# A change to a kernel

A Trainium2 kernel in Tile for eight cores. Each change is traced through the code before it is run; then its result is given, and at the end why.

## The inputs

From the reference program:

~~~python
D_MODEL = 2048
BATCH = 1
SEQ = 256
DEPTH = 2
HEAD_DIM = 64
BLOCK = 128
GROUP_WIDTH = D_MODEL // 4
MIX_WIDTH = 4 * GROUP_WIDTH
ROPE_THETA = 10000.0
NEG_INF = -1e30
LN_EPS = 1e-5
RMS_EPS = 1e-5
A_HEADS = GROUP_WIDTH // HEAD_DIM
A_KV_HEADS = 2
SWA_WINDOW = 128
B_HEADS = GROUP_WIDTH // (2 * HEAD_DIM)
B_VDIM = 2 * HEAD_DIM
C_HEADS = GROUP_WIDTH // HEAD_DIM
DILATION_PAIRS = ((128, 1), (512, 4), (2048, 16))
D_HEADS = GROUP_WIDTH // HEAD_DIM
IDX_HEADS = 8
IDX_DIM = 64
DSA_TOPK_MAX = 256
PEER_HEADS = 8
PEER_TOPK = 16
N_KEYS = 128
N_EXPERTS = N_KEYS * N_KEYS
PEER_QDIM = 256
PEER_HALF = PEER_QDIM // 2
PEER_BLOCK = 128
ALPHA = (2 * DEPTH) ** 0.25
BETA = (8 * DEPTH) ** -0.25
VALUE_SLOTS = (2, 5, 8, 11)
IN_WIDTH = sum(IN_SPLITS)
kernel_name = 'hybrid_headgroup_swa_diff_dilated_dsa_peer_deepnorm'
_drawn_inputs = setup_float32
def setup_float32(seed: int = 0) -> dict:
    key = jax.random.key(0)
    ks = jax.random.split(key, 14)
    f = jnp.float32
    offsets = np.concatenate([[0], np.cumsum(IN_SPLITS)])
    col_scale = np.ones((IN_WIDTH,), np.float32)
    for slot in VALUE_SLOTS:
        col_scale[offsets[slot]:offsets[slot + 1]] = BETA
    x = jax.random.normal(ks[0], (BATCH, SEQ, D_MODEL), f)
    w_in = jax.random.normal(ks[1], (DEPTH, D_MODEL, IN_WIDTH), f) * (D_MODEL ** -0.5) * jnp.asarray(col_scale)
    attn_sinks = 0.5 * jax.random.normal(ks[2], (DEPTH, A_HEADS), f)
    diff_lambda = 0.1 * jax.random.normal(ks[3], (DEPTH, 4, HEAD_DIM), f)
    diff_norm_g = 1.0 + 0.02 * jax.random.normal(ks[4], (DEPTH, B_VDIM), f)
    w_out = jax.random.normal(ks[5], (DEPTH, MIX_WIDTH, D_MODEL), f) * (MIX_WIDTH ** -0.5) * BETA
    ln1_g = 1.0 + 0.02 * jax.random.normal(ks[6], (DEPTH, D_MODEL), f)
    ln1_b = 0.02 * jax.random.normal(ks[7], (DEPTH, D_MODEL), f)
    peer_wq = jax.random.normal(ks[8], (DEPTH, D_MODEL, PEER_HEADS * PEER_QDIM), f) * (D_MODEL ** -0.5)
    peer_keys = jax.random.normal(ks[9], (DEPTH, PEER_HEADS, 2, N_KEYS, PEER_HALF), f) * (PEER_HALF ** -0.5)
    peer_u = jax.random.normal(ks[10], (DEPTH, N_EXPERTS, D_MODEL), f) * (D_MODEL ** -0.5)
    peer_v = jax.random.normal(ks[11], (DEPTH, N_EXPERTS, D_MODEL), f) * BETA * (PEER_HEADS ** -0.5)
    ln2_g = 1.0 + 0.02 * jax.random.normal(ks[12], (DEPTH, D_MODEL), f)
    ln2_b = 0.02 * jax.random.normal(ks[13], (DEPTH, D_MODEL), f)
    return {'x': x, 'w_in': w_in, 'attn_sinks': attn_sinks, 'diff_lambda': diff_lambda,
            'diff_norm_g': diff_norm_g, 'w_out': w_out, 'ln1_g': ln1_g, 'ln1_b': ln1_b,
            'peer_wq': peer_wq, 'peer_keys': peer_keys, 'peer_u': peer_u, 'peer_v': peer_v,
            'ln2_g': ln2_g, 'ln2_b': ln2_b}
def setup_float32(seed=0):
    import zlib
    import numpy as np
    out = dict(_drawn_inputs(seed))
    spreads = {}
    factors = {'attn_sinks': 8.0, 'diff_lambda': 5.29, 'diff_norm_g': 7.636}
    for name, (base, spread) in spreads.items():
        noise = np.random.default_rng([zlib.crc32(name.encode()), seed]).standard_normal(out[name].shape)
        drawn = base * np.exp(spread * noise) if base else spread * noise
        out[name] = __import__('jax').numpy.asarray(drawn.astype(out[name].dtype))
    for name, factor in factors.items():
        out[name] = (out[name] * factor).astype(out[name].dtype)
    return out
def setup_inputs():
    return {k: jnp.asarray(v).astype(jnp.bfloat16) for k, v in setup_float32(0).items()}
~~~

## The kernel

This version passes the check below. Parts that the changes do not touch are left out, as marked.

~~~python
import math
import ml_dtypes
import numpy as np
import concourse.bass as bass
from concourse import mybir
BF = mybir.dt.bfloat16
F32 = mybir.dt.float32
U32 = mybir.dt.uint32
AL = mybir.AluOpType
AF = mybir.ActivationFunctionType
AX = mybir.AxisListType
E = mybir.EngineType
GROUPS = [list(range(8))]
DEPTH = 2
ALPHA = (2 * DEPTH) ** 0.25
EPS = 1e-5
NEG = -1e30
MARK = -3e38
SCALE = 0.125
OFF = dict(aq=0, ak=512, av=640, bq=768, bk=1280, bv=1792, cq=2304, ck=2816, cv=3328,
           dq=3840, dk=4352, dv=4416, iq=4480, ik=4992, iw=5056)
TC = 16
def input_shard_spec():
    a = ("core_a", "core_b", "hbm")
    return {
        "peer_u": (None, a, None),
        "peer_v": (None, a, None),
        "peer_wq": (None, None, a),
        "peer_keys": (None, a, None, None, None),
    }
def _tables():
# ... lines 32 to 35 left out
    cos4, sin4 = np.tile(cos, (4, 1)), np.tile(sin, (4, 1))
# ... lines 37 to 52 left out
    iota = np.tile(np.arange(128)[None, :], (128, 1))
    iota16 = np.tile(np.arange(16)[None, :], (128, 1))
# ... lines 55 to 63 left out
def kernel(tc, ins, outs):
# ... lines 65 to 70 left out
    SYNC = mybir.DependencyInfo(mybir.DependencyClass.Sync, mybir.DependencyReason.DATA)
    from contextlib import ExitStack
    with ExitStack() as st:
# ... lines 74 to 78 left out
        banks = {k: [ps.tile([128, 512], F32, name=f"{k}{i}", tag=f"{k}{i}", bufs=1) for i in range(n)] for k, n in (("mm", 4), ("pa", 2), ("pb", 2))}
        turn = dict.fromkeys(banks, 0)
        def pst(name, tag, bufs, dt=F32):
            t = banks[tag][turn[tag] % bufs]
            turn[tag] += 1
            return t if dt == F32 else t[:].bitcast(dt)
        class Ring:
            def __init__(self, pool, bufs):
                self.pool, self.bufs, self.at = pool, bufs, {}
            def tile(self, shape, dt, name, bufs=None):
                n = bufs or self.bufs
                ts, i = self.at.get(name, ([], 0))
                if i < n:
                    ts.append(self.pool.tile(shape, dt, name=f"{name}_{i}", tag=f"{name}_{i}", bufs=1))
                self.at[name] = (ts, i + 1)
                return ts[i % n]
        def mm(name, dt=F32):
            return pst(name, "mm", 4, dt)
        def pa(name, dt=F32):
            return pst(name, "pa", 2, dt)
        def pb(name, dt=F32):
            return pst(name, "pb", 2, dt)
        ctab = cst.tile([128, table.shape[1]], BF, name="ctab_s")
        def C(k):
            return ctab[:, at[k][0]:at[k][1]]
        ident = C("ident")
        n0 = at["iota"][0]
        xt = [cst.tile([128, 8, 8, 32], BF, name=f"xt{h}") for h in range(2)]
        xrow = [wts.tile([128, 2048], BF, name=f"xrow{b}", tag="un", bufs=2) for b in range(2)]
        xown = wts.tile([32, 2048], BF, name="xown", tag="rcv1")
# ... lines 109 to 113 left out
        def big(dst, src, depth=3):
            i = nc.sync.dma_start(out=dst, in_=src)
            if gate[0] is not None:
                tc.add_manual_dep(i.ins, gate[0].ins.name, SYNC, reason="bulk load behind the exchange")
                gate[0] = None
            if len(chain) >= depth:
                tc.add_manual_dep(i.ins, chain[-depth].ins.name, SYNC, reason="bounded prefetch")
            chain.append(i)
        base = cst.tile([128, 1], F32, name="base")
        eps = cst.tile([128, 1], F32, name="eps")
        nc.vector.memset(eps[:], EPS)
        lnrow = cst.tile([128, 128], BF, name="lnrow")
        lnp = cst.tile([128, DEPTH, 4, 16], BF, name="lnp")
        sinks = cst.tile([128, DEPTH, 1], BF, name="sinks")
        lamr = cst.tile([128, DEPTH, 256], BF, name="lamr")
        sgrow = cst.tile([DEPTH, 64], BF, name="sgrow")
        def xk(m):
            return xt[m // 8][:, :, m % 8, :]
        def load_params():
            for l in range(DEPTH):
                for i, k in enumerate(("ln1_g", "ln1_b", "ln2_g", "ln2_b")):
                    r = (l * 4 + i) * 16
                    nc.scalar.dma_start(out=lnrow[r:r + 16, :], in_=ins[k][l].rearrange("(m p) -> m p", p=128))
                nc.gpsimd.dma_start(out=lamr[:, l, :], in_=ins["diff_lambda"][l].rearrange("a b -> (a b)").unsqueeze(0).to_broadcast([128, 256]))
        def load_own():
            for l in range(DEPTH):
                nc.sync.dma_start(out=sinks[:, l, :],
                                  in_=ins["attn_sinks"][l, bass.ds(pid, 1)].unsqueeze(0).to_broadcast([128, 1]))
                nc.sync.dma_start(out=sgrow[l:l + 1, :], in_=ins["diff_norm_g"][l, bass.ds((pid % 2) * 64, 64)].unsqueeze(0))
            nc.sync.dma_start(out=base[:], in_=bdram[bass.ds(pid, 1), :].rearrange("a p -> p a"))
        def load_win(l, defer=None):
            w = {k: wts.tile([128, 16, n], BF, name=f"w{k}", tag=f"w{k}")
                 for k, n in (("2", 128), ("3", 200), ("0", 128), ("1", 128), ("v", 256), ("4", 128), ("5", 128))}
            def ld(k, c, o, n):
                src = w_in[l, :, o:o + n] if isinstance(o, int) else w_in[l, :, bass.ds(o, n)]
                def go():
                    big(w[k][:, :, c:c + n], src.rearrange("(m p) c -> p m c", p=128))
                if defer is None:
                    go()
                else:
                    defer.append(go)
# ... lines 155 to 174 left out
        def load_wout(l):
            wo = wts.tile([128, 2, 2048], BF, name="wo", tag="wo")
            for j, hf, o in ((0, 0, 0), (0, 64, 1024), (1, 0, 512), (1, 64, 1536)):
                big(wo[hf:hf + 64, j, :], w_out[l, bass.ds(pid * 64 + o, 64), :])
            return wo
        def load_wq(l):
            wq = wts.tile([128, 16, 256], BF, name="wq", tag="wo")
            big(wq[:], ins["peer_wq"][l].rearrange("(m p) c -> p m c", p=128))
            return wq
        def load_un(l, j):
            if 2 <= j < 6:
                un = wts.tile([128, 2, 2048], BF, name="uns", tag="slab", bufs=8)
            else:
                un = wts.tile([128, 2, 2048], BF, name="un", tag="un", bufs=2)
            for a in range(2):
                i = 2 * j + a
                big(un[:, a, :], ins["peer_u"][l, i * 128:(i + 1) * 128, :])
            return un
        def load_v(l, s):
            v = wts.tile([128, 16, 256], BF, name="v", tag="slab", bufs=8)
            for a in range(2):
                big(v[:, 8 * a:8 * a + 8, :], ins["peer_v"][l, a * 1024:(a + 1) * 1024, s * 256:(s + 1) * 256].rearrange("(i p) d -> p i d", p=128))
            return v
        def all_gather(dst, src, pattern="R p f -> S p R f"):
            with tc.collective(replica_groups=GROUPS, shared_outs=[dst], sems=1) as cc:
                (recv,) = cc.sems
                inc = cc.remote_dma_broadcast_einops(dst, src, remote_sem=recv, repeat=pattern)
                cc.wait_inc(recv, inc, acquire=[dst])
        def exchange(dsts, srcs, **how):
            with tc.collective(replica_groups=GROUPS, shared_outs=dsts, sems=len(dsts)) as cc:
                sems = list(cc.sems)
                incs = [cc.remote_dma_broadcast_einops(d, a, remote_sem=r, **how) for d, a, r in zip(dsts, srcs, sems)]
                for d, r, n in zip(dsts, sems, incs):
                    cc.wait_inc(r, n, acquire=[d])
        def all_to_all(snd):
            rcv = [wts.tile([128, 8, 256], BF, name=f"rcv{h}", tag=f"rcv{h}") for h in range(2)]
            exchange([r[:] for r in rcv], [a[:].rearrange("p s m t -> p s (m t)") for a in snd], rearrange="R p S f -> S p R f")
            return rcv
        def send_tiles():
            return [wts.tile([128, 8, 8, 32], BF, name=f"snd{h}", tag=f"snd{h}") for h in range(2)]
# ... lines 215 to 217 left out
        xres = cst.tile([128, 16, 32], F32, name="xres")
# ... lines 219 to 230 left out
        ninv = cst.tile([128, 128], BF, name="ninv")
        nc.vector.tensor_scalar(out=ninv[:], in0=C("ones"), scalar1=1.0 / 2048, scalar2=None, op0=AL.mult)
        vinv = cst.tile([128, 128], BF, name="vinv")
        nc.vector.tensor_scalar(out=vinv[:], in0=C("ones"), scalar1=1.0 / 128, scalar2=None, op0=AL.mult)
        neglam = cst.tile([128, DEPTH], F32, name="neglam")
        sgain = cst.tile([64, DEPTH], F32, name="sgain")
        sinkf = cst.tile([128, DEPTH], F32, name="sinkf")
        nsink = cst.tile([128, DEPTH], F32, name="nsink")
        kts = [cst.tile([128, 2, 128], BF, name=f"kt{l}") for l in range(DEPTH)]
        def derive_scalars(S):
            for l in range(DEPTH):
                lam_init = 0.8 - 0.6 * math.exp(-0.3 * l)
                pr = ln.tile([128, 2, 64], F32, name="pr")
                lv = lamr[:, l, :].rearrange("p (a b c) -> p a b c", a=2, b=2)
                yield "DVE", 0.2
                nc.vector.tensor_tensor(out=pr[:], in0=lv[:, :, 0, :], in1=lv[:, :, 1, :], op=AL.mult)
                sm = ln.tile([128, 2], F32, name=f"sm{l}")
                yield "DVE", 0.2
# ... lines 249 to 255 left out
                nc.vector.tensor_copy(out=sinkf[:, l:l + 1], in_=sinks[:, l, :])
                nc.vector.tensor_scalar(out=nsink[:, l:l + 1], in0=sinks[:, l, :], scalar1=-1.0, scalar2=None, op0=AL.mult)
            S.sig("scalars")
        def derive_rows(S):
# ... lines 260 to 270 left out
            for l in range(DEPTH):
                yield "DVE", 0.1
                nc.vector.tensor_scalar(out=sgain[:, l:l + 1], in0=pt[0:64, 640 + l:641 + l], scalar1=0.2 + 0.6 * math.exp(-0.3 * l), scalar2=None, op0=AL.mult)
            S.rel("mm", slot)
            S.sig("rows")
# ... lines 276 to 285 left out
        knt = wts.tile([128, DEPTH, 2, 128], BF, name="knt", tag="rcv0")
        kns = [knt[:, l] for l in range(DEPTH)]
        def late_loads():
            nc.sync.dma_start(out=ctab[:, n0:], in_=cdram[:, n0:])
            for l in range(DEPTH):
                nc.sync.dma_start(out=kns[l], in_=ins["peer_keys"][l, 0].rearrange("s n c -> n s c"))
        blks = [(0, 0, 128), (1, 128, 256)]
        class Weave:
            def __init__(self, t0):
                self.free = {"PE": t0, "ACT": t0, "DVE": t0}
                self.ev, self.chains, self.now, self.closing = {}, [], t0, False
                self.slots = {"mm": 4, "pa": 2, "pb": 2, "rl": 3}
                self.taken = {k: 0 for k in self.slots}
                self.freed = {k: {} for k in self.slots}
            def add(self, gen, low=False):
                c = dict(g=gen, ready=self.now, low=low, need=None)
                self.chains.append(c)
                self.step(c)
            def step(self, c):
                try:
                    c["need"] = next(c["g"])
                except StopIteration:
                    self.chains.remove(c)
            def sig(self, key, extra=0.0):
                self.ev[key] = self.now + 0.15 + extra
            def take(self, tag):
                self.taken[tag] += 1
                return self.taken[tag] - 1
            def rel(self, tag, i):
                self.freed[tag][i] = self.now
            def start(self, c):
                n = c["need"]
                t = max(c["ready"], self.free[n[0]])
                if len(n) > 2 and n[2]:
                    i = self.taken[n[2]] - self.slots[n[2]]
                    if i >= 0:
                        if i not in self.freed[n[2]]:
                            return None
                        t = max(t, self.freed[n[2]][i] + 0.15)
                return t
            def run(self, until=None):
                while self.chains:
                    moved = False
                    for c in list(self.chains):
                        while c in self.chains and c["need"][0] in ("wait", "at"):
                            k, v = c["need"]
                            if k == "wait" and v not in self.ev:
                                break
                            c["ready"] = max(c["ready"], self.ev[v] if k == "wait" else v)
# ... lines 335 to 337 left out
                    for i, c in enumerate(self.chains):
                        if c["need"][0] != "wait":
                            t = self.start(c)
                            if t is not None:
                                cand.append((t, i, c))
                    if until is not None and not [c for c in self.chains if not c["low"]]:
                        return
                    if not cand:
# ... lines 346 to 363 left out
        def ut_slab(l, j, out, dve, hold, S=None, wide=False):
            un = pre.pop((l, j))
            ut = wts.tile([128, 16, 256], BF, name="ut", tag="slab", bufs=8)
            left = [4]
            def go():
                pre[(l, j + 6)] = load_un(l, j + 6)
            def evac(mq, pt, tag, slot):
                dst = ut[:, mq * 4:mq * 4 + 4, :].rearrange("p m e -> p (m e)")
                if dve and mq % 2:
                    yield "DVE", 0.6
                    nc.vector.tensor_copy(out=dst, in_=pt[:])
# ... lines 375 to 389 left out
            for mq in range(4):
                tag, mk = ("pa", pa) if mq % 2 or (S and not wide) else ("mm", mm)
                yield "PE", 0.6, tag
                slot = S.take(tag) if S else 0
# ... lines 394 to 402 left out
        def flush(inst):
            if held:
                gate[0] = inst
            while held:
                held.pop(0)()
        def slab(dve=True, hold=None, S=None, wide=False):
            if fills:
                yield from fills.pop(0)[1](dve, hold, S, wide)
        def fill(n, dve=True):
            for _ in range(n):
                for _ in slab(dve):
                    pass
        def queue_ut(l):
            out = []
            target[0] = l
            for j in range(6):
                if (l, j) not in pre:
                    pre[(l, j)] = load_un(l, j)
            for j in range(8):
                fills.append((j, lambda dve, hold, S, wide, j=j: ut_slab(l, j, out, dve, hold, S, wide)))
            return out
        def add_ln(rcv, l, which, last=False):
            S = Weave(0.0)
            z = [ln.tile([128, 8, 32], F32, name=f"z{h}") for h in range(2)]
            zz = [ln.tile([128, 8, 64], BF, name=f"zz{h}") for h in range(2)]
            sv = ln.tile([128, 3, 32], F32, name="sv")
            xo = [ln.tile([128, 8, 32], BF, name=f"xo{h}", bufs=2) for h in range(2)]
            ms = [slice(0, 8), slice(8, 16)]
            stp, ends = [], []
            def bt(a):
                return a.unsqueeze(1).to_broadcast([128, 8, 32])
            def bm(i, h):
                return lnp[:, l, 2 * which + i, ms[h]].unsqueeze(2).to_broadcast([128, 8, 32])
            def square(h):
                yield "ACT", 0.3
                nc.scalar.activation(out=zz[h][:, :, 32:64], in_=z[h][:], func=AF.Square)
                S.sig(f"sq{h}")
            def reduce(h):
# ... lines 441 to 446 left out
                nc.vector.scalar_tensor_tensor(out=z[h][:].rearrange("p m t -> p (m t)"), in0=xres[:, ms[h], :].rearrange("p m t -> p (m t)"),
                                               scalar=ALPHA, in1=zp[:, 0:256], op0=AL.mult, op1=AL.add)
                S.rel("mm", slot)
                S.add(square(h))
# ... lines 451 to 462 left out
            def scale():
                yield "ACT", 0.24
                nc.scalar.activation(out=sv[:, 2, :], in_=sv[:, 2, :], func=AF.Ln, bias=eps[:])
                yield "ACT", 0.24
                nc.scalar.activation(out=sv[:, 2, :], in_=sv[:, 2, :], func=AF.Exp, scale=-0.5)
                S.sig("rstd")
            def apply():
                yield "wait", "st1"
                yield "DVE", 0.5
                nc.vector.tensor_copy(out=sv[:, 0:2, :].rearrange("p a t -> p (a t)"), in_=stp[1][:, 0:64])
                nc.vector.tensor_tensor(out=sv[:, 2, :], in0=sv[:, 0, :], in1=sv[:, 0, :], op=AL.mult)
                nc.vector.tensor_tensor(out=sv[:, 2, :], in0=sv[:, 1, :], in1=sv[:, 2, :], op=AL.subtract)
                S.rel("mm", stp[0])
                S.add(scale())
                for h in range(2):
                    yield "DVE", 0.7
                    nc.vector.tensor_tensor(out=z[h][:], in0=z[h][:], in1=bt(sv[:, 0, :]), op=AL.subtract)
                    nc.vector.tensor_tensor(out=z[h][:], in0=z[h][:], in1=bm(0, h), op=AL.mult)
                yield "wait", "rstd"
                for h in range(2):
                    yield "DVE", 0.7
                    nc.vector.tensor_tensor(out=z[h][:], in0=z[h][:], in1=bt(sv[:, 2, :]), op=AL.mult)
                    nc.vector.tensor_tensor(out=xo[h][:], in0=z[h][:], in1=bm(1, h), op=AL.add)
                ends.append(S.now)
# ... lines 487 to 492 left out
            def slabs():
                while fills:
                    j = fills[0][0]
                    if (target[0], j) not in pre:
                        return
                    if S.now + 2.5 > (ends[0] + 3.8 if ends else 1e9):
                        return
                    yield from slab(True, True, S, True)
# ... lines 501 to 507 left out
        def attention(l, w, wo, wk):
            S = Weave(9.0 if l == 0 else 0.0)
            arrive = {"2": 11.4, "3": 15.9, "4": 21, "5": 25, "0": 28, "1": 31, "vb": 34, "va": 37} if l == 0 else {}
            rp = {}
            mt = [wk.tile([128, 256], BF, name=f"mt{i}", bufs=1) for i in range(2)]
            vd = wk.tile([128, 2, 64], BF, name="vd", bufs=1)
            vs = wk.tile([128, 2, 256], BF, name="vs", bufs=1)
            iw = wk.tile([128, 2, 8], F32, name="iw", bufs=1)
            nsel = wk.tile([128, 384], BF, name="nsel", bufs=1)
            iqa = wts.tile([128, 8, 256], BF, name="iqa", tag="iqa")
            dg = [wts.tile([128, 8, 128], BF, name=f"dg{b}", tag=f"snd{b}") for b in range(2)]
            xtc = wts.tile([128, 16, 8, 32], BF, name="xtc", tag="at")
            for h in range(2):
                nc.vector.tensor_copy(out=xtc[:, 8 * h:8 * h + 8], in_=xt[h][:].rearrange("p r m t -> p m r t"))
            def xc(m, b):
                return xtc[:, m, 4 * b:4 * b + 4, :].rearrange("p r t -> p (r t)")
            def finish(i, pp, slot):
                qb = wk.tile([128, 256], BF, name=f"qb{i}", bufs=1)
                r = wk.tile([128, 256], BF, name=f"rp{i}", bufs=1)
# ... lines 527 to 530 left out
                yield "DVE", 0.33
                nc.vector.tensor_tensor(out=r[:], in0=pp[:, 256:512], in1=C("sin"), op=AL.mult)
                S.rel("mm", slot)
                yield "DVE", 0.2
                nc.vector.tensor_tensor(out=qb[:], in0=qb[:], in1=C("cos"), op=AL.mult)
                yield "DVE", 0.2
                nc.vector.tensor_tensor(out=r[:], in0=qb[:], in1=r[:], op=AL.add)
# ... lines 538 to 542 left out
            def proj(i):
                wt = w[str(i)]
                if str(i) in arrive:
                    yield "at", arrive[str(i)]
                for q in range(4):
                    yield "PE", 0.8, "mm" if q == 0 else None
                    if q == 0:
                        slot, pp = S.take("mm"), mm("pp")
                    for m in range(4 * q, 4 * q + 4):
                        nc.tensor.matmul(pp[:, 0:256], lhsT=wt[:, m, 0:128], rhs=xk(m), start=(m == 0), stop=(m == 15))
                S.add(finish(i, pp, slot))
            def small_values():
                yield "PE", 0.8, "pb"
                slot, pv = S.take("pb"), pb("pv")
                for b in range(2):
                    if b:
                        yield "PE", 0.8
                    for m in range(16):
                        nc.tensor.matmul(pv[:, b * 72:b * 72 + 72], lhsT=xc(m, b), rhs=w["3"][:, m, 128:200], start=(m == 0), stop=(m == 15))
                S.add(small_finish(pv[:, 0:144].rearrange("p (b c) -> p b c", b=2), slot))
            def small_finish(pvv, slot):
                yield "DVE", 0.1
                nc.vector.tensor_scalar(out=iw[:], in0=pvv[:, :, 0:8], scalar1=SCALE * 8 ** -0.5, scalar2=None, op0=AL.mult)
                yield "ACT", 0.16
                nc.scalar.copy(out=vd[:], in_=pvv[:, :, 8:72])
                S.rel("pb", slot)
                S.sig("vd")
                S.add(diags(1))
                S.add(diags(0))
            def diags(b):
                for h in range(8):
                    if h % 3 == 2 or b == 0:
                        yield "ACT", 0.3
                        nc.scalar.activation(out=dg[b][:, h, :], in_=ident, func=AF.Copy, scale=iw[:, b, h:h + 1])
                    else:
                        yield "DVE", 0.17
                        nc.vector.tensor_scalar(out=dg[b][:, h, :], in0=ident, scalar1=iw[:, b, h:h + 1], scalar2=None, op0=AL.mult)
                S.sig(f"dg{b}")
            def values(key, c0):
                if key in arrive:
                    yield "at", arrive[key]
                for b in range(2):
                    for q in range(2):
                        yield "PE", 0.8, "mm" if b == q == 0 else None
                        if b == q == 0:
                            slot, pv = S.take("mm"), mm("pvs")
                        for m in range(8 * q, 8 * q + 8):
                            nc.tensor.matmul(pv[:, b * 128:(b + 1) * 128], lhsT=xc(m, b), rhs=w["v"][:, m, c0:c0 + 128], start=(m == 0), stop=(m == 15))
                S.add(values_finish(key, c0, pv, slot))
            def values_finish(key, c0, pv, slot):
                yield "ACT", 0.27
                nc.scalar.copy(out=vs[:, :, c0:c0 + 128], in_=pv[:, 0:256].rearrange("p (b c) -> p b c", b=2))
                S.rel("mm", slot)
                S.sig(key)
            def project():
                yield from proj(2)
                yield from proj(3)
                yield from small_values()
                S.add(index_scores(*blks[1]))
                for i in (4, 5, 0, 1):
                    yield from proj(i)
                yield from values("vb", 128)
                yield from values("va", 0)
            def index_scores(b, c0, nk):
                per = 512 // nk
                n = 8 // per
                yield "wait", "iqa"
                yield "wait", "rp3"
                yield "PE", 0.15, "mm"
                slot, sc = S.take("mm"), mm("scp")
                mark = nc.tensor.matmul(sc[:, 0:nk], lhsT=ident, rhs=C("causal")[:, c0:c0 + nk], start=True, stop=False)
                for i in range(n):
                    S.add(index_part(sc, b, nk, per, i, slot))
            def index_part(sc, b, nk, per, i, slot):
                yield "PE", 0.3, "pb"
                s1, rps = S.take("pb"), pb("rps")
                for j in range(per):
                    mi = nc.tensor.matmul(rps[:, j * nk:(j + 1) * nk], lhsT=iqa[64:128, per * i + j, b * 128:(b + 1) * 128], rhs=rp[3][64:128, 0:nk], start=True, stop=True)
                if b == 1 and i == 0:
                    flush(mi)
                    S.sig("flushed", 8.0)
# ... lines 624 to 627 left out
                s2, rl = S.take("rl"), wk.tile([128, 512], BF, name="rl", bufs=3)
# ... lines 629 to 646 left out
            def top64(sc, b, c0, nk, slot):
                wrk = wk.tile([128, nk], F32, name=f"wrk{b}", bufs=1)
                src = sc
                for r in range(8):
                    m8 = wk.tile([128, 8], F32, name=f"m8{b}", bufs=2)
# ... lines 652 to 658 left out
                yield "DVE", 0.2
                nc.vector.tensor_scalar(out=nsel[:, c0:c0 + nk], in0=wrk[:, 0:nk], scalar1=-2e38, scalar2=NEG, op0=AL.is_gt, op1=AL.mult)
                S.sig(f"sel{b}")
            def softmax(tg, qt, kt, r0, mask, out, extra=None, cnt=None, sink=False, sub=blks):
# ... lines 663 to 671 left out
                mx = wk.tile([128, 2], F32, name="mx" + tg, bufs=1)
# ... lines 673 to 675 left out
                ng = wk.tile([128, 2], F32, name="ng" + tg, bufs=1)
                bs = slice(sub[0][0], sub[-1][0] + 1)
                yield "DVE", 0.1
                if sink:
                    nc.vector.tensor_scalar(out=ng[:, bs], in0=mx[:, bs], scalar1=-SCALE, scalar2=nsink[:, l:l + 1], op0=AL.mult, op1=AL.min)
                else:
                    nc.vector.tensor_scalar(out=ng[:, bs], in0=mx[:, bs], scalar1=-SCALE, scalar2=None, op0=AL.mult)
                p = wk.tile([128, 384], BF, name="p" + tg, bufs=1)
                sm = wk.tile([128, 2], F32, name="smx" + tg, bufs=1)
# ... lines 685 to 689 left out
                if sink:
                    es = wk.tile([128, 2], F32, name="es", bufs=1)
                    yield "ACT", 0.19
                    nc.scalar.activation(out=es[:], in_=ng[:], func=AF.Exp, bias=sinkf[:, l:l + 1])
                if cnt is not None:
                    p2 = wk.tile([128, 384], BF, name="pc" + tg, bufs=1)
                    for b, c0, nk in sub:
                        yield "DVE", 0.05 + nk / 800
                        nc.vector.scalar_tensor_tensor(out=p2[:, c0:c0 + nk], in0=p[:, c0:c0 + nk], scalar=1.0, in1=cnt[:, c0:c0 + nk],
                                                       op0=AL.mult, op1=AL.mult, accum_out=sm[:, b:b + 1])
                    p = p2
                yield "DVE", 0.1 + (0.1 if sink else 0)
                if sink:
                    nc.vector.tensor_tensor(out=sm[:], in0=sm[:], in1=es[:], op=AL.add)
                rc = wk.tile([128, 2], F32, name="rc" + tg, bufs=1)
                nc.vector.reciprocal(out=rc[:, bs], in_=sm[:, bs])
                out.extend((p, rc))
            def norm(p, rc, sub=blks, act=False):
                for b, c0, nk in sub:
                    if act:
                        yield "ACT", 0.3
                        nc.scalar.activation(out=p[:, c0:c0 + nk], in_=p[:, c0:c0 + nk], func=AF.Copy, scale=rc[:, b:b + 1])
                        continue
                    yield "DVE", 0.18
                    nc.vector.tensor_scalar(out=p[:, c0:c0 + nk], in0=p[:, c0:c0 + nk], scalar1=rc[:, b:b + 1], scalar2=None, op0=AL.mult)
            def ptrans(p, tg, out, js=(0, 1, 2)):
                yield "PE", 0.1 * len(js), "pa"
                slot, pt = S.take("pa"), pa("ptp", BF)
                for j in js:
                    nc.tensor.transpose(pt[:, j * 128:(j + 1) * 128], p[:, j * 128:(j + 1) * 128], ident)
                t = wk.tile([128, 384], BF, name="pts" + tg, bufs=1)
                sl = slice(js[0] * 128, js[-1] * 128 + 128)
                yield "ACT", 0.06 + 0.1 * len(js)
                nc.scalar.copy(out=t[:, sl], in_=pt[:, sl])
                S.rel("pa", slot)
                out.append(t)
            def av(op, r0, nr, t, vv, v0, bb=(0, 1)):
                if 0 in bb:
                    nc.tensor.matmul(op[r0:r0 + nr, 0:128], lhsT=vv[:, 0, v0:v0 + nr], rhs=t[:, 0:128], start=True, stop=True)
                if 1 in bb:
                    nc.tensor.matmul(op[r0:r0 + nr, 128:256], lhsT=vv[:, 0, v0:v0 + nr], rhs=t[:, 128:256], start=True, stop=False)
                    nc.tensor.matmul(op[r0:r0 + nr, 128:256], lhsT=vv[:, 1, v0:v0 + nr], rhs=t[:, 256:384], start=False, stop=True)
            def chain_d(b):
# ... lines 733 to 742 left out
                av(op, 64, 64, ts[0], vd, 0, (b,))
                cs = slice(b * 128, (b + 1) * 128)
                yield "ACT", 0.2
                nc.scalar.copy(out=mt[1][64:128, cs], in_=op[64:128, cs])
# ... lines 747 to 766 left out
            def half_b(i):
# ... lines 768 to 772 left out
                if i == 2:
                    yield "wait", "scalars"
                    yield "DVE", 0.1
                    nc.vector.tensor_scalar(out=rc[:], in0=rc[:], scalar1=neglam[:, l:l + 1], scalar2=None, op0=AL.mult)
                else:
                    yield from norm(p, rc)
                S.sig(f"b{i}")
            def chain_b():
# ... lines 781 to 783 left out
                pd = wk.tile([128, 384], BF, name="pd", bufs=1)
                for b, c0, nk in blks:
                    yield "DVE", 0.05 + nk / 800
                    nc.vector.scalar_tensor_tensor(out=pd[:, c0:c0 + nk], in0=p2[:, c0:c0 + nk], scalar=r2[:, b:b + 1], in1=p1[:, c0:c0 + nk],
                                                   op0=AL.mult, op1=AL.add)
                ts = []
                yield from ptrans(pd, "b", ts)
                yield "wait", "vb"
                yield "PE", 0.4, "mm"
                slot, op = S.take("mm"), mm("opb")
                av(op, 0, 128, ts[0], vs, 128)
                sq = wk.tile([128, 256], BF, name="sq", bufs=1)
                yield "ACT", 0.27
                nc.scalar.activation(out=sq[:], in_=op[:, 0:256], func=AF.Square)
                yield "PE", 0.15
                nc.tensor.matmul(op[:, 256:512], lhsT=vinv[:], rhs=sq[:], start=True, stop=True)
                rs = wk.tile([64, 256], F32, name="rs", bufs=1)
                yield "ACT", 0.4
                nc.scalar.activation(out=rs[:], in_=op[0:64, 256:512], func=AF.Ln, bias=eps[0:64, :])
                yield "ACT", 0.4
                nc.scalar.activation(out=rs[:], in_=rs[:], func=AF.Exp, scale=-0.5)
                yield "wait", "rows"
                yield "DVE", 0.4
                nc.vector.scalar_tensor_tensor(out=mt[1][0:64, :], in0=op[0:64, 0:256], scalar=sgain[:, l:l + 1], in1=rs[:], op0=AL.mult, op1=AL.mult)
                S.rel("mm", slot)
                S.sig("mtb")
            snd = []
            def project_out():
                for k in ("mta", "mtc", "mtb"):
                    yield "wait", k
                def first(mp, yp):
                    def one(q, j):
                        cs = slice((2 * mp + j) * 128, (2 * mp + j + 1) * 128)
                        nc.tensor.matmul(yp[:, j * 256:(j + 1) * 256], lhsT=wo[0][:, q, cs], rhs=mt[q][:], start=(q == 0), stop=(q == 1))
                    one(0, 0)
                    return one
                for mp in range(8):
                    yield "PE", 0.17, "mm"
                    slot, yp = S.take("mm"), mm("yp")
                    S.add(out_rest(mp, first(mp, yp), yp, slot))
            def out_rest(mp, one, yp, slot):
                yield "wait", "mtd1"
                yield "wait", "mtd0"
                if mp:
                    yield "wait", f"yp{mp - 1}"
                else:
                    snd.extend(send_tiles())
                yield "PE", 0.5
                one(1, 0)
                one(0, 1)
                one(1, 1)
                S.sig(f"yp{mp}")
                dst = snd[mp // 4][:, :, 2 * (mp % 4):2 * (mp % 4) + 2, :].rearrange("p s m t -> p m s t")
                src = yp[:].rearrange("p (m s t) -> p m s t", m=2, s=8)
                if mp % 2:
                    yield "DVE", 0.6
                    nc.vector.tensor_copy(out=dst, in_=src)
                else:
                    yield "ACT", 0.48
                    nc.scalar.copy(out=dst, in_=src)
                S.rel("mm", slot)
            def slabs(n):
                yield "wait", "flushed"
                yield "at", 43.0 if l == 0 else 3.0
                for i in range(n):
                    if not fills or S.closing:
                        return
                    j = fills[0][0]
                    if l == 0:
                        yield "at", 43.0 + 3.3 * j
                    if j > 5:
                        yield "wait", f"slab{j - 6}" if l == 0 else "flushed"
                    yield from slab(True, None, S)
            for g in (project(), chain_d(1), chain_d(0), half_b(1), half_b(2), chain_b(),
                      chain_ac("a", 0, sink=True), chain_ac("c", 64, cnt=C("cnt")), project_out()):
                S.add(g)
            S.add(slabs(8), low=True)
            if l == 0:
                S.add(derive_scalars(S))
                S.add(derive_rows(S))
            else:
                S.sig("scalars")
                S.sig("rows")
            S.run(until=True)
            S.closing = True
            while S.chains:
                S.run()
            return all_to_all(snd)
        def peer(l, uts, wq, wk):
            qt = wk.tile([128, 2, 256], BF, name="qt", bufs=1)
            def qproj(s):
                qp = mm("qp")
                for m in range(16):
                    mi = nc.tensor.matmul(qp[:, 0:256], lhsT=wq[:, m, s * 128:(s + 1) * 128], rhs=xk(m), start=(m == 0), stop=(m == 15))
                    if s == 0 and m == 8:
                        flush(mi)
                        gate[0] = mi
                nc.scalar.copy(out=qt[:, s, :], in_=qp[:, 0:256])
            def top16(src, n, vals, idx):
                nc.vector.max(out=vals[:, 0:8], in_=src)
                wt = wk.tile([128, 256], F32, name="wrk")
                nc.vector.match_replace(out=wt[:, 0:n], in_to_replace=vals[:, 0:8], in_values=src, imm_value=MARK)
                nc.vector.max(out=vals[:, 8:16], in_=wt[:, 0:n])
                nc.vector.max_index(out=idx[:, 0:8], in_max=vals[:, 0:8], in_values=src)
                nc.vector.max_index(out=idx[:, 8:16], in_max=vals[:, 8:16], in_values=wt[:, 0:n])
            selas = {}
            io16 = C("iota16")
            ksd = {}
            def key_scores(b):
                sp = mm("ksp")
                for s in range(2):
                    nc.tensor.matmul(sp[:, s * 128:(s + 1) * 128], lhsT=qt[:, s, b * 128:(b + 1) * 128], rhs=kts[l][:, s, :], start=True, stop=True)
                ks = ksd[b] = wk.tile([128, 256], F32, name="ks")
                nc.scalar.copy(out=ks[:], in_=sp[:, 0:256])
            def select(b):
                ks = ksd[b]
                v16 = wk.tile([128, 2, 16], F32, name="v16")
                i16 = wk.tile([128, 2, 16], U32, name="i16")
                c16 = wk.tile([128, 16], F32, name="c16")
                p16 = wk.tile([128, 16], U32, name="p16")
                for s in range(2):
                    top16(ks[:, s * 128:(s + 1) * 128], 128, v16[:, s, :], i16[:, s, :])
                cd = wk.tile([128, 16, 16], F32, name="cd")
                nc.vector.tensor_tensor(out=cd[:], in0=v16[:, 0, :].unsqueeze(2).to_broadcast([128, 16, 16]),
                                        in1=v16[:, 1, :].unsqueeze(1).to_broadcast([128, 16, 16]), op=AL.add)
                top16(cd[:].rearrange("p a b -> p (a b)"), 256, c16, p16)
                ngc = wk.tile([128, 1], F32, name="ngc")
                nc.vector.tensor_scalar(out=ngc[:], in0=c16[:, 0:1], scalar1=-1.0, scalar2=None, op0=AL.mult)
                ge = wk.tile([128, 16], F32, name="ge")
                gs = wk.tile([128, 1], F32, name="gs")
                nc.scalar.activation(out=ge[:], in_=c16[:], func=AF.Exp, bias=ngc[:], accum_out=gs[:])
                selp = wk.tile([128, 3, 16], BF, name="selp")
                ib = wk.tile([128, 2, 16], BF, name="ib")
                nc.vector.tensor_copy(out=ib[:], in_=i16[:])
                ab = wk.tile([128, 2, 16], U32, name="ab")
                nc.vector.tensor_scalar(out=ab[:, 0], in0=p16[:], scalar1=4, scalar2=None, op0=AL.logical_shift_right)
                nc.vector.tensor_scalar(out=ab[:, 1], in0=p16[:], scalar1=15, scalar2=None, op0=AL.bitwise_and)
                abf = wk.tile([128, 2, 16], BF, name="abf")
                nc.vector.tensor_copy(out=abf[:], in_=ab[:])
                oh = wk.tile([128, 2, 16, 16], BF, name="oh16")
                nc.vector.tensor_tensor(out=oh[:].rearrange("p s k j -> p (s k) j"),
                                        in0=abf[:].rearrange("p s k -> p (s k)").unsqueeze(2).to_broadcast([128, 32, 16]),
                                        in1=io16.unsqueeze(1).to_broadcast([128, 32, 16]), op=AL.is_equal)
                nc.vector.tensor_tensor(out=oh[:], in0=oh[:], in1=ib[:].unsqueeze(2).to_broadcast([128, 2, 16, 16]), op=AL.mult)
                sx = wk.tile([128, 32], F32, name="sx")
                nc.vector.tensor_reduce(out=sx[:], in_=oh[:].rearrange("p s k j -> p (s k) j"), axis=AX.X, op=AL.add)
                nc.vector.tensor_copy(out=selp[:, 0:2].rearrange("p s k -> p (s k)"), in_=sx[:])
                gr = wk.tile([128, 1], F32, name="gr")
                nc.vector.reciprocal(out=gr[:], in_=gs[:])
                nc.vector.tensor_scalar(out=selp[:, 2, :], in0=ge[:], scalar1=gr[:], scalar2=None, op0=AL.mult)
                sela = selas[b] = wk.tile([128, 8, 48], BF, name="sela")
                all_gather(sela[:], selp[:].rearrange("p a k -> p (a k)"))
            hh = [wts.tile([128, 8, 256], BF, name=f"hh{q}", tag=f"rcv{q}") for q in range(2)]
            hps = {}
            def hidden(i):
                if i % 2 == 0:
                    if len(uts) <= i // 2:
                        fill(1, dve=False)
                    hps[0] = pa("hp")
                hp, a = hps[0], i % 2
                for m in range(16):
                    nc.tensor.matmul(hp[:, a * 256:(a + 1) * 256], lhsT=uts[i // 2][:, m, a * 128:(a + 1) * 128], rhs=xk(m), start=(m == 0), stop=(m == 15))
                if a:
                    nc.scalar.activation(out=hh[i // 8][:, i % 8 - 1:i % 8 + 1, :].rearrange("p i t -> p (i t)"), in_=hp[:], func=AF.Gelu)
                    vsl.append(load_v(l, i // 2))
                    more(1)
            at_ = wts.tile([128, 2, 16, 128], BF, name="at", tag="at")
            iot = C("iota").rearrange("p (a b) -> p a b", b=2)
            w1a = wts.tile([128, 2, 16, 128], BF, name="w1", tag="wo")
            sTs, gps, vsl, s2s = {}, {}, [], {}
            def stage_sel(b):
                sa = selas[b][:].rearrange("p r (a k) -> p a r k", a=3)
                sp = pb("selt", BF)
                for a in range(3):
                    stg = wk.tile([128, 8, 16], BF, name="stg", bufs=3)
                    nc.vector.tensor_copy(out=stg[:], in_=sa[:, a])
                    nc.tensor.transpose(sp[:, a * 128:(a + 1) * 128], stg[:].rearrange("p r k -> p (r k)"), ident)
                sT = sTs[b] = wk.tile([128, 3, 128], BF, name="sT")
                nc.vector.tensor_scalar(out=sT[:, 0, :], in0=sp[:, 0:128], scalar1=base[:], scalar2=None, op0=AL.subtract)
                nc.vector.tensor_copy(out=sT[:, 2, :], in_=sp[:, 256:384])
                s2 = s2s[b] = wk.tile([128, 128, 2], BF, name="s2")
                nc.vector.tensor_copy(out=s2[:], in_=sp[:, 128:256].unsqueeze(2).to_broadcast([128, 128, 2]))
            def weights(b):
                w1, sT = w1a[:, b], sTs[b]
                for i in range(16):
                    nc.vector.tensor_scalar(out=w1[:, i, :], in0=sT[:, 0, :], scalar1=float(i), scalar2=None, op0=AL.is_equal)
                nc.vector.tensor_tensor(out=w1, in0=w1, in1=sT[:, 2, :].unsqueeze(1).to_broadcast([128, 16, 128]), op=AL.mult)
            def gates(b, c):
                w1, sT = w1a[:, b], sTs[b]
                oh = wk.tile([128, TC, 64, 2], BF, name="oh", bufs=3)
                nc.vector.tensor_tensor(out=oh[:], in0=s2s[b][:, c * TC:(c + 1) * TC, :].unsqueeze(2).to_broadcast([128, TC, 64, 2]),
                                        in1=iot.unsqueeze(1).to_broadcast([128, TC, 64, 2]), op=AL.is_equal)
                if c % 2 == 0:
                    gps[0] = pb("gp")
                gp = gps[0]
                for t in range(TC):
                    tt = (c % 2) * TC + t
                    nc.tensor.matmul(gp[:, tt * 16:(tt + 1) * 16], lhsT=oh[:, t].rearrange("p a b -> p (a b)"), rhs=w1[:, :, c * TC + t], start=True, stop=True)
                if c % 2:
                    sl = slice((c - 1) * TC, (c + 1) * TC)
                    nc.scalar.copy(out=at_[:, b, :, sl], in_=gp[:].rearrange("p (t i) -> p i t", i=16))
            snd = send_tiles()
            def activate(b):
                for q in range(2):
                    isl = slice(8 * q, 8 * q + 8)
                    nc.vector.tensor_tensor(out=at_[:, b, isl, :], in0=at_[:, b, isl, :], in1=hh[q][:, :, b * 128:(b + 1) * 128], op=AL.mult)
            yps = {}
            def combine(b, m):
                if m % 4 == 0:
                    yps[0] = mm("yp")
                yp, k = yps[0], m % 4
                for i in range(16):
                    nc.tensor.matmul(yp[:, k * 128:(k + 1) * 128], lhsT=vsl[m // 2][:, i, (m % 2) * 128:(m % 2 + 1) * 128], rhs=at_[:, b, i, :], start=(i == 0), stop=(i == 15))
                if k == 3:
                    nc.scalar.copy(out=snd[m // 8][:, 4 * b:4 * b + 4, m % 8 - 3:m % 8 + 1, :].rearrange("p s m t -> p m s t"),
                                   in_=yp[:].rearrange("p (m s t) -> p m s t", m=4, s=4))
            def more(n):
                while n and later:
                    later.pop(0)()
                    n -= 1
            qproj(0)
            qproj(1)
            hidden(0)
            key_scores(0)
            key_scores(1)
            hidden(1)
            select(0)
            for i in range(2, 6):
                hidden(i)
            select(1)
            for i in range(6, 8):
                hidden(i)
            stage_sel(0)
            weights(0)
            hidden(8)
            hidden(9)
            for i in range(10, 16):
                if i < 14:
                    gates(0, 2 * (i - 10))
                    gates(0, 2 * (i - 10) + 1)
                if i == 12:
                    stage_sel(1)
                hidden(i)
            weights(1)
            gates(1, 0)
            gates(1, 1)
            activate(0)
            for m in range(16):
                combine(0, m)
                if m % 2 == 0:
                    more(1)
                if m % 2 == 1 and m < 12:
                    gates(1, 2 + m // 2)
            nc.scalar.preload_act_table_set("natural_log_exp_and_others")
            if l + 1 < DEPTH:
                for j in range(2):
                    pre[(l + 1, j)] = load_un(l + 1, j)
            activate(1)
            for m in range(16):
                combine(1, m)
                if m % 2 and m < 8 and l + 1 < DEPTH:
                    pre[(l + 1, 2 + m // 2)] = load_un(l + 1, 2 + m // 2)
            return all_to_all(snd)
        xo = None
        uts = None
        later = []
        for l in range(DEPTH):
            wo = [load_wout(l) if l == 0 else None]
            if l == 0:
                late_loads()
            if l == 0:
                uts = queue_ut(0)
            with tc.sbuf_pool(name=f"wa{l}", bufs=2, reuse_waits="tile") as wpool:
                wk = Ring(wpool, 2)
                rcv = attention(l, win, wo, wk)
            wq = load_wq(l)
            if l + 1 < DEPTH:
                win = load_win(l + 1, later)
            add_ln(rcv, l, 0)
            with tc.sbuf_pool(name=f"wp{l}", bufs=2, reuse_waits="tile") as wpool:
                wk = Ring(wpool, 2)
                rcv = peer(l, uts, wq, wk)
            if l + 1 < DEPTH:
                uts = queue_ut(l + 1)
            xo = add_ln(rcv, l, 1, last=(l + 1 == DEPTH))
        fp = mm("fp", BF)
        for m in range(16):
            q, j = divmod(m, 4)
            nc.tensor.transpose(fp[32 * q:32 * q + 32, j * 128:(j + 1) * 128], xo[m // 8][:, m % 8, :], ident)
        fin = ln.tile([128, 512], BF, name="fin")
        nc.scalar.copy(out=fin[:], in_=fp[:, 0:512])
        fall = wts.tile([128, 8, 512], BF, name="fall", tag="at")
        all_gather(fall[:], fin[:])
        for q in range(4):
            eng = nc.sync if q % 2 else nc.scalar
            eng.dma_start(out=outs[0][0].rearrange("(r t) d -> t r d", t=32)[:, :, q * 512:(q + 1) * 512], in_=fall[32 * q:32 * q + 32])
~~~

## The check

Each version is built for the chip and then run in the instruction-level simulator with its race detector on. The run must end, and the outputs must be finite and agree with the reference within bounds. A version can fail by a data race, a semaphore race, a deadlock, NaN or inf, wrong values, a read of memory that it has not written, or a refusal by the build. The simulator fills memory that was never written with NaN and refuses most reads of bytes that still belong to an earlier tile. Tile gives a tile its slot at its first write; tiles of one tag take their slots in the order in which the code first writes them, while other ready work may be reordered; a deadlock over slots is found when the kernel is built. The race detector takes semaphore waits and drains, with what follows from them, as order. Queue order serves between TensorE's matmuls and transposes, except in the row-tile case below; on another engine it does not order a compute instruction's write after an earlier compute instruction's read, whatever the distance. It also counts as data races, when nothing orders them, two engines on one PSUM bank and 32-partition quadrant, reads included; two matmuls from different row tiles of one tiling mode into one bank and quadrant; and two Pool instructions in which different Q7 cores both read or both write the same 16 partitions, the cores being counted from each operand's start partition. A wait on an engine's compute instruction covers its earlier compute instructions. Most reads of SBUF or PSUM bytes last written under another tensor's name are refused, padding included.

## Change 1, to the kernel above

~~~diff
--- before.py
+++ after.py
@@ -983,10 +983,10 @@
                     sl = slice((c - 1) * TC, (c + 1) * TC)
                     nc.scalar.copy(out=at_[:, b, :, sl], in_=gp[:].rearrange("p (t i) -> p i t", i=16))
             snd = send_tiles()
-            def activate(b):
-                for q in range(2):
-                    isl = slice(8 * q, 8 * q + 8)
-                    nc.vector.tensor_tensor(out=at_[:, b, isl, :], in0=at_[:, b, isl, :], in1=hh[q][:, :, b * 128:(b + 1) * 128], op=AL.mult)
+            def activate(b, i0, i1):
+                q = i0 // 8
+                nc.vector.tensor_tensor(out=at_[:, b, i0:i1, :], in0=at_[:, b, i0:i1, :],
+                                        in1=hh[q][:, i0 - 8 * q:i1 - 8 * q, b * 128:(b + 1) * 128], op=AL.mult)
             yps = {}
             def combine(b, m):
                 if m % 4 == 0:
@@ -1008,37 +1008,37 @@
             key_scores(1)
             hidden(1)
             select(0)
-            for i in range(2, 6):
+            for i in range(2, 8):
                 hidden(i)
             select(1)
-            for i in range(6, 8):
-                hidden(i)
+            hidden(8)
             stage_sel(0)
             weights(0)
-            hidden(8)
             hidden(9)
-            for i in range(10, 16):
-                if i < 14:
-                    gates(0, 2 * (i - 10))
-                    gates(0, 2 * (i - 10) + 1)
-                if i == 12:
-                    stage_sel(1)
+            hidden(10)
+            stage_sel(1)
+            hidden(11)
+            for i in range(12, 16):
+                gates(0, 2 * (i - 12))
+                gates(0, 2 * (i - 12) + 1)
                 hidden(i)
-            weights(1)
-            gates(1, 0)
-            gates(1, 1)
-            activate(0)
+                if i == 15:
+                    weights(1)
+                    activate(0, 0, 8)
+                    activate(0, 8, 14)
+            activate(0, 14, 16)
             for m in range(16):
                 combine(0, m)
                 if m % 2 == 0:
                     more(1)
-                if m % 2 == 1 and m < 12:
-                    gates(1, 2 + m // 2)
+                if 2 <= m < 10:
+                    gates(1, m - 2)
             nc.scalar.preload_act_table_set("natural_log_exp_and_others")
             if l + 1 < DEPTH:
                 for j in range(2):
                     pre[(l + 1, j)] = load_un(l + 1, j)
-            activate(1)
+            activate(1, 0, 8)
+            activate(1, 8, 16)
             for m in range(16):
                 combine(1, m)
                 if m % 2 and m < 8 and l + 1 < DEPTH:
~~~

### Trace

1. The hunks in order.
 - Hunk 1: `activate(b)`, which looped `q` over 0 and 1, becomes `activate(b, i0, i1)`, a single DVE multiply on `at_` and `hh[q]` with `q = i0 // 8`.
 - Hunk 2a: `select(1)` moves from after `hidden(5)` to after `hidden(7)`. `stage_sel(0)` and `weights(0)` move behind `hidden(8)`. `stage_sel(1)` now sits between `hidden(10)` and `hidden(11)`. `gates(0, c)` runs at i = 12..15. `weights(1)` and two parts of `activate(0, ..)` come at i = 15, and the third part follows the loop. This touches the pb banks, `w1a`, `at_`, `sT`, `s2` and `oh`.
 - Hunk 2b: all of `gates(1, c)` moves into `combine(0, m)`, m = 2..9. `activate(1)` becomes two calls.

2. Do the new index ranges cover the old ones?
 - `activate(0, 0, 8)`: q = 0, `at_[:, 0, 0:8, :]` against `hh[0][:, 0:8, 0:128]`, both [128, 8, 128].
 - `activate(0, 8, 14)`: q = 1, `hh[1][:, 0:6, ..]`, six rows on each side.
 - `activate(0, 14, 16)`: q = 1, `hh[1][:, 6:8, ..]`, two rows.
 - `activate(1, 0, 8)` and `activate(1, 8, 16)` use columns 128:256.
 Each of the 16 rows is multiplied exactly once per b, and no call straddles row 8. Both inputs are bf16 in SBUF starting at partition 0, so the different-quadrant hazard that the Trainium skill's VectorE page describes does not arise.

3. Are the `hh` rows written before they are read? `hidden(i)` for odd i writes `hh[i // 8][:, i % 8 - 1:i % 8 + 1, :]`. Thus `hidden(7)` finishes `hh[0]`, `hidden(13)` writes rows 4:6 of `hh[1]`, and `hidden(15)` writes rows 6:8. All three parts of `activate(0, ..)` follow `hidden(15)` in the code, since the `if i == 15` block stands after `hidden(i)`. The reads come after the writes in tracing order, and the dependencies are recorded on these tiles.

4. Are all `gates(0, c)` done before `activate(0, ..)`? For i = 12 the calls are c = 0, 1; for i = 13 c = 2, 3; for i = 15 c = 6, 7. The copy on odd c writes `sl = slice((c - 1) * TC, (c + 1) * TC)`: 0:32 for c = 1, 32:64 for c = 3, 96:128 for c = 7. All 128 tokens of `at_[:, 0]` are therefore filled before the block at i = 15 multiplies them. A multiply before its fill would have read NaN or been overwritten; neither occurs.

5. Same question for b = 1. `if 2 <= m < 10` gives `gates(1, 0)` at m = 2, `gates(1, 1)` at m = 3, `gates(1, 4)` at m = 6 and `gates(1, 7)` at m = 9. That is eight calls, in order, and `activate(1, 0, 8)` comes after the loop. `weights(1)` precedes them, inside the i = 15 block.

6. Can a pair sharing `gps[0]` be split by another pb user? The even c takes `pb("gp")` and the odd c reuses `gps[0]`. For b = 0, both calls of a pair are adjacent. For b = 1, `combine(0, 3)` stands between c = 0 and c = 1, yet `combine` takes only `mm("yp")`. `stage_sel` is the other pb user, and both its calls precede the first gates call. The pb turns within one peer run are: sel 0, sel 1, four gp pairs for b = 0, four for b = 1, over two banks. Each bank is a persistent tile, so a new matmul into it waits for the ACT copy or DVE reads of its earlier contents. Each 16-column product has `start=True, stop=True`, so clearing the bank's bits, as the PSUM page says `first_mm` does, loses no partial sum.

7. Could a split of the `hp` pair do harm? `stage_sel(0)` and `weights(0)` now fall between `hidden(8)` (a = 0) and `hidden(9)` (a = 1), and `stage_sel(1)` between `hidden(10)` and `hidden(11)`. The open tile is `hps[0]`, a pa bank. `stage_sel` writes a pb bank, and `fill` is called only on even i, before `pa("hp")`. Columns 0:256 are stopped before columns 256:512 begin, so the two halves survive. `gates` between `hidden(12)` and `hidden(13)` is likewise pb only.

8. Ring depth now that `stage_sel(1)` runs before all of `gates(0, ..)`: `sT` and `s2` have the ring default of 2 buffers, and one peer run allocates each twice. `sTs[0]`, `s2s[0]` keep buffer 0 while `sTs[1]`, `s2s[1]` take buffer 1. `stg` cycles through 3, each copied and transposed at once. `oh` cycles through 3, each consumed by its own 16 matmuls. `sela` has 2 buffers, and `selas[0]` is read by `stage_sel(0)` after `select(1)` has filled the other buffer. `ks` also has 2, and `select(1)` reads the second after `key_scores(1)` wrote it. No live value is displaced.

9. `w1a` halves: `weights(0)` writes `w1a[:, 0]` before `gates(0, 0)`, and `weights(1)` writes `w1a[:, 1]`, disjoint from what `gates(0, ..)` reads. It shares tag `wo` with `wq`, whose last read is in `qproj(1)`, long before. `at_` on tag `at` is first written at `gates(0, 1)`, after attention's `xtc`.

10. Could slot order or the load chain change into a cycle? `load_v`, `fill` and `more(1)` hang on the `hidden` order 0..15 and on even m of `combine(0, m)`, and the direct `load_un` calls stand behind that loop and at odd m < 8 of `combine(1, m)`, none of which changed. The slab sequence and the `chain` edges stay as they were. `hidden` depends on none of the moved DVE work. What `later` holds beyond the printed `ld` lines is left out (`load_win`), and no guess is made. The last use of `w1a` moves from m = 11 to m = 9, so it is released earlier in the order. No dependency pointing backwards was found.

11. Collectives: `select(0)` then `select(1)` still issue their gathers in that order, on every core, before the final `all_to_all`. Each has its own semaphore block, and `cc.wait_inc(recv, inc, acquire=[dst])` precedes the reads in `stage_sel`. The later position of the second gather only shifts it among `hidden` matmuls, so the semaphore pairing is untouched.

12. Exp in `select(1)` sits between Gelu calls, as it did after `hidden(5)`. The ScalarE page says the compiler back end normally puts a table load before every activation that needs one, so the values stand. No tensor, name or shape is added, so space does not grow.

13. Weighing: no fault was found. The riskiest new access is `activate(0, 14, 16)` reading `hh[1][:, 6:8]` just ahead of `combine(0, 0)`. It is closed by `hidden(15)`'s Gelu write standing earlier in the order, with the call itself before the `combine` loop. The forecast is a pass; what doubt remains lies in the left-out lines.

Verdict before the run: it passes the check (chance of passing: 94 in 100).

### Result

The version passed the check.

## Why change 1 passed

A near version read memory that it had not written, or went out of bounds:

~~~text
concourse.bass_interp.WorkerFailure: Worker process crashed during simulation: 1 (exit code 1), 2 (exit code 1), 3 (exit code 1), 4 (exit code 1), 5 (exit code 1), 6 (exit code 1), 7 (exit code 1), 8 (exit code 1)
Worker 1 raised RuntimeError: Attempt to read data for sbuf tensor at_1121 (id: 147) accessed memory that's potentially conflicting with
- xtc_260 (line 519, id: 52)
(The other workers' errors are in this exception's `raised`, and on stderr.)
~~~

From that version to this one:

~~~diff
--- before.py
+++ after.py
@@ -1023,5 +1023,5 @@
                 gates(0, 2 * (i - 12) + 1)
                 hidden(i)
-                if i == 14:
+                if i == 15:
                     weights(1)
                     activate(0, 0, 8)
~~~

The place most easily broken is the order between the last gate fills and the first multiply of half 0. `activate(0, 0, 8)` reads all 128 tokens of `at_[:, 0, 0:8, :]`, and the ACT copy in `gates` fills them 32 at a time, on odd c only. `gates(0, 5)` at i = 14 fills 64:96, and `gates(0, 7)` at i = 15 fills 96:128. With `if i == 15:` after `hidden(i)`, all four fills precede the multiply in program order, so each read has a recorded writer to wait for.

The near version had `if i == 14:`. There the first multiply read tokens 96:128 before any write under the name `at_`. The tile uses tag `"at"`, like attention's `xtc`, and both hold 4096 bf16 per partition, so those bytes still carried `xtc`'s data. The message names this pair, `at_1121` against `xtc_260`. The bytes within the tile are not printed; 96:128 follows from the code.

The `hh` operand was not at fault: `activate(0, 8, 14)` stops at rows that `hidden(13)` had written. The deciding rule, that most reads of bytes last written under another tensor's name are refused, comes from the stated check and shows in the message. No chip run is shown.

The trace in hindsight. The forecast was right. Step 4 decided it: it ran the odd-c copies up to 96:128 for c = 7 and set them before the block at i = 15.

Step 4 is false where it says that a multiply before its fill "would have read NaN"; the later fill would indeed overwrite its product, but the run already ends at the read. `at_` covers exactly the bytes that `xtc` had written, so an early read is refused for holding another tile's data, as the near version's message shows.

The other recounted numbers hold. The pass settles for this check the doubts on ring depth, bank turns and slot order. Step 10 left open what `load_win` adds to `later`, and step 13 its remaining doubt in the left-out lines. Step 13 called the `hh[1][:, 6:8]` read the riskiest; the near version failed on the `at_` operand instead.

To carry over. When an in-place multiply is moved up into a loop that fills its tile in column slices, list the slices filled by that trip for every operand, and check that the last slice is written before the first full-width read, above all where the tile's tag held another tile before.
